# A change to a kernel

A Trainium2 kernel in Tile. Each change is traced through the code before it is run; then its result is given, and at the end why.

## The inputs

From the reference program:

~~~python
D_MODEL = 1024
BATCH = 1
SEQ = 1024
DEPTH = 1
DEC_BATCH = 8
DEC_SEQ = 1
PAST_LEN = 4096
PAGE_SIZE = 128
N_HEADS = 8
HEAD_DIM = 64
D_ATT = N_HEADS * HEAD_DIM
N_IDX_HEADS = 8
IDX_DIM = 64
TOPK_MAX = 256
D_RNN = D_MODEL - D_ATT
N_RNN_BLOCKS = 8
RNN_BLOCK = D_RNN // N_RNN_BLOCKS
CONV_W = 4
LRU_C = 8.0
N_BUCKETS = 32
MAX_DISTANCE = 128
D_FF = 4 * D_MODEL
DN_ALPHA = (2 * DEPTH) ** 0.25
DN_BETA = (8 * DEPTH) ** -0.25
LN_EPS = 1e-5
Q_BLOCK = 128
IN_SIZES = (D_ATT, D_ATT, D_ATT, N_IDX_HEADS * IDX_DIM, IDX_DIM, N_IDX_HEADS, D_RNN, D_RNN)
D_IN = sum(IN_SIZES)
kernel_name = "hymba_dsa_rglru_decoder_step"
_first_inputs = setup_inputs
_narrow_inputs = setup_inputs
~~~

The reference program's inputs, by name, type and shape:

~~~text
x_prompt: float32 [1, 1024, 1024]
x_sample: float32 [8, 1, 1024]
cache_k: float32 [1, 320, 128, 8, 64]
cache_v: float32 [1, 320, 128, 8, 64]
cache_k_idx: float32 [1, 320, 128, 64]
state_h: float32 [1, 8, 512]
state_conv: float32 [1, 8, 3, 512]
page_table: int32 [8, 32]
rel_bias: float32 [32, 8]
w_in: float32 [1, 1024, 3144]
conv_w: float32 [1, 4, 512]
conv_b: float32 [1, 512]
w_a: float32 [1, 8, 64, 64]
b_a: float32 [1, 8, 64]
w_x: float32 [1, 8, 64, 64]
b_x: float32 [1, 8, 64]
lru_lambda: float32 [1, 512]
w_out: float32 [1, 1024, 1024]
ln1_g: float32 [1, 1024]
ln1_b: float32 [1, 1024]
w_up: float32 [1, 1024, 4096]
b_up: float32 [1, 4096]
w_down: float32 [1, 4096, 1024]
b_down: float32 [1, 1024]
ln2_g: float32 [1, 1024]
ln2_b: float32 [1, 1024]
~~~

## The kernel

This version passes the check below. Parts that the changes do not touch are left out, as marked.

~~~python
import math
from contextlib import ExitStack
import numpy as np
import concourse.bass as bass
from concourse import mybir
F32 = mybir.dt.float32
F32R = mybir.dt.float32r
BF = mybir.dt.bfloat16
F16 = mybir.dt.float16
I32 = mybir.dt.int32
U8 = mybir.dt.uint8
U16 = mybir.dt.uint16
AF = mybir.ActivationFunctionType
OP = mybir.AluOpType
AX = mybir.AxisListType
PSUM = bass.MemoryType.PSUM
P = 128
L = 1024
NS = 8
NT = L + NS
D = 1024
KT = 8
H = 8
HD = 64
TOPK = 256
NB = 8
# ... lines 27 to 32 left out
FM = float(np.finfo(np.float32).max)
# ... lines 34 to 97 left out
MOFF = [0]
# ... lines 99 to 137 left out
    for gi, nm in enumerate(("w_a", "w_x")):
# ... lines 139 to 163 left out
def post(r):
# ... lines 165 to 167 left out
    cs = csT.reshape(P, 4, 3, NS).transpose(3, 2, 1, 0).reshape(1, NS, 3, 512)
# ... lines 169 to 178 left out
class Weave:
# ... lines 180 to 183 left out
    SLACK = 0.15
# ... lines 185 to 188 left out
        self.done = {}
        self.slots = {k: [0.0] * n for k, n in slots.items()}
# ... lines 191 to 194 left out
    def fire(self, name):
        self.done[name] = self.now
# ... lines 197 to 199 left out
    def _advance(self, c):
        while True:
            if isinstance(c["wait"], str):
                if c["wait"] not in self.done:
                    return False
                c["ready"] = max(c["ready"], self.done[c["wait"]])
# ... lines 206 to 221 left out
    def run(self, *streams):
        cs = [{"label": lb, "bonus": bo, "gen": g, "ready": 0.0, "wait": None, "cur": None} for lb, bo, g in streams]
        chains = []
        self.free_chains = chains
        while True:
# ... lines 227 to 233 left out
            if not chains:
                if any(c["gen"] is not None for c in cs):
                    raise RuntimeError("blocked on " + ", ".join(f"{c['label']}:{c['wait']}" for c in cs if c["gen"] is not None))
                return
            cand = []
            for ch in chains:
# ... lines 240 to 250 left out
                e, _, tab = e.partition(".")
# ... lines 252 to 256 left out
            _, _, e, t0 = min(cand, key=lambda x: x[3])
            t, ch, e, _ = min((x for x in cand if x[2] == e and x[3] <= t0 + self.SLACK), key=lambda x: (-x[1]["bonus"], x[3]))
# ... lines 259 to 289 left out
def _op(eng, cost, emit=None, acq=(), rel=()):
    return (eng, cost, emit, tuple(acq), tuple(rel))
def _d1(n):
    return 0.07 + n / 960.0
def _d2(n):
    return 0.07 + n / 1920.0
def _dr(n):
    return 0.14 + n / 960.0
def _pe(n):
    return 0.005 + n / 2265.0
def _a(n):
    return 0.09 + n / 1200.0
def _pt(n):
    return 0.17 + n * 2.08e-3
def _ps(n):
    return 0.25 + n * 0.833e-3
def _dma(nbytes):
    return (nbytes / 360e3, 2.0)
def build(tc, I, O, dbg=None, stop=99):
    nc = tc.nc
    ctx = ExitStack()
    V, S, G, T, SY = nc.vector, nc.scalar, nc.gpsimd, nc.tensor, nc.sync
    def split(hi, lo, src, eng_lo=None):
        S.activation(out=hi, in_=src, func=AF.Copy)
        (eng_lo or V).tensor_tensor(out=lo, in0=src, in1=hi.bitcast(F32), op=OP.subtract)
    def dump(name, ap):
        if dbg is not None and name in dbg:
            SY.dma_start(out=dbg[name], in_=ap)
    with ctx:
        ctx.enter_context(tc.manual_schedule())
        p0 = ctx.enter_context(tc.tile_pool(name="p0", bufs=1))
        mm = ctx.enter_context(tc.tile_pool(name="mm", bufs=4, space=PSUM))
        pr = ctx.enter_context(tc.tile_pool(name="pr", bufs=2, space=PSUM))
        uid = [0]
        def nm(s):
            uid[0] += 1
            return f"{s}_{uid[0]}"
        def bank():
            return mm.tile([P, 512], F32, name=nm("bank"), tag="mm")
        def cdma(out, k, rows=P):
# ... lines 330 to 336 left out
        XH = p0.tile([P, KT, NT], F32R, name="XH", tag="XH")
        XL = p0.tile([P, KT, NT], F32R, name="XL", tag="XL")
        p1 = ctx.enter_context(ExitStack())
        p1c = p1.enter_context(tc.tile_pool(name="p1", bufs=1))
# ... lines 341 to 349 left out
        W = Weave(MARK or (lambda *a: None), mm=4, pr=2, t4=3, kf=4, V4=4, raw=2, kp=4, wh=2, wl=2, u2=2, bm=4, qbc=2, mn=4, ml=6, z=12, mv=2, sd=3, rr=4, rx=2, bst=4)
# ... lines 351 to 353 left out
        def C(k, rows=P):
            o, w = _COFF[k]
            return sm[:rows, o:o + w]
        def raw_tile():
            return p0.tile([P, KT, P], F32, name=nm("raw"), tag="raw", bufs=2)
        def g_x():
            def chain(g, c0, n, kp):
# ... lines 361 to 366 left out
                def hi():
                    S.activation(out=XH[:, ks, c0:c0 + n], in_=box["t"], func=AF.Copy)
                def lo():
                    V.tensor_tensor(out=XL[:, ks, c0:c0 + n], in0=box["t"], in1=XH[:, ks, c0:c0 + n].bitcast(F32), op=OP.subtract)
                    if kp == 3:
                        W.fire(f"x{g}")
                    if not g:
                        W.fire(f"x0.{kp}")
# ... lines 375 to 385 left out
        def g_w():
            def chain(i):
# ... lines 388 to 392 left out
                def hi():
                    wh = p1c.tile([P, KT, P], F32R, name=nm("wh"), tag="wh", bufs=2)
                    wl = p1c.tile([P, KT, P], F32R, name=nm("wl"), tag="wl", bufs=2)
                    ws[i] = (wh, wl)
                    S.activation(out=wh, in_=box["r"], func=AF.Copy)
                def lo():
                    wh, wl = ws[i]
                    (V if i < 2 else G).tensor_tensor(out=wl, in0=box["r"], in1=wh.bitcast(F32), op=OP.subtract)
                    W.fire(f"w{i}")
# ... lines 402 to 405 left out
        def group(i, gi, sinks):
            c0, n = GROUPS[gi]
            box = {}
            def mms(k0):
                def f():
                    wh, wl = ws[i]
# ... lines 412 to 431 left out
        def copy(e, out, in_, scale=None):
# ... lines 433 to 456 left out
        def g_proji():
            for t in range(4):
                yield f"w{t}"
                for gi in range(3):
                    if t == 0 and gi:
                        yield f"x{gi}"
                    def hi(eng, gi, c0, n, ps, t=t):
                        m = min(n, L - c0)
                        for e in range(2):
                            S.activation(out=QI[e * 64:e * 64 + 64, 2 * t + e, c0:c0 + m], in_=ps[e * 64:e * 64 + 64, :m], func=AF.Copy)
                    def lo(eng, gi, c0, n, ps, t=t):
                        m = min(n, L - c0)
                        for e in range(2):
                            a, b, h = e * 64, 64 - e * 64, 2 * t + e
                            V.tensor_tensor(out=QI[b:b + 64, h, c0:c0 + m], in0=ps[a:a + 64, :m],
                                            in1=QI[a:a + 64, h, c0:c0 + m].bitcast(F32), op=OP.subtract)
                        if gi == 2:
                            V.tensor_copy(out=qis[:, t, :], in_=ps[:, m:n])
# ... lines 475 to 483 left out
            def alloc():
                kw["k"], kw["w"] = kft("kif"), kft("wif", (8, NT))
            for gi in range(3):
                def s1(eng, gi, c0, n, ps):
                    if gi == 0:
                        alloc()
                    S.activation(out=kw["k"][64:128, c0:c0 + n], in_=ps[64:128, :n], func=AF.Copy)
                    S.activation(out=kw["w"][:, c0:c0 + n], in_=ps[0:8, :n], func=AF.Copy)
                    m = min(n, L - c0)
                    for a in (64, 0):
                        S.activation(out=KI[a:a + 64, 0, c0:c0 + m], in_=kw["k"][64:128, c0:c0 + m], func=AF.Copy)
                def s2(eng, gi, c0, n, ps):
                    m = min(n, L - c0)
                    for a in (64, 0):
                        V.tensor_tensor(out=KI[a:a + 64, 1, c0:c0 + m], in0=kw["k"][64:128, c0:c0 + m],
                                        in1=KI[64:128, 0, c0:c0 + m].bitcast(F32), op=OP.subtract)
                    if gi == 2:
                        V.tensor_copy(out=kis[64:128, :], in_=ps[64:128, m:n])
                        V.tensor_copy(out=kis[0:64, :], in_=ps[64:128, m:n])
                        SY.dma_start(out=O["kiT"], in_=kw["k"][64:128, :])
                        W.fire("ki")
# ... lines 505 to 513 left out
        CUT = {1: (128, 0), 2: (256, 0), 3: (384, 0), 4: (512, 0), 5: (384, 256), 6: (512, 256), 7: (512, 384), 8: (512, 512)}
        def g_idx():
# ... lines 516 to 525 left out
            for qb in range(NB - 1, 1, -1):
                n = (qb + 1) * P
                n0, n1 = CUT[qb + 1]
                for h in range(H):
                    box = {}
                    def mms(box=box, qb=qb, h=h, n0=n0, n1=n1):
                        pt = pr.tile([P, 2, 512], F32, name=nm("pair"), tag="pr")
# ... lines 533 to 540 left out
                    def relu(box=box, n=n, n0=n0, n1=n1):
                        rl = t4("rl", (P, L))
                        box["rl"] = rl
                        pt = box["pt"]
# ... lines 545 to 605 left out
                V.tensor_copy(out=ptb, in_=bx["pb"])
# ... lines 607 to 622 left out
                def f():
                    pc, hf = u // 2, u % 2
                    kp = bx["KB"][u // 2 % 2][:, (u % 2) * 512:(u % 2) * 512 + 512]
                    kps[u] = kp
                    G.indirect_dma_start(out=kp, out_offset=None, in_=I["cki"],
                                         in_offset=bass.IndirectOffsetOnAxis(ap=idx[:, hf, pc:pc + 1], axis=0))
# ... lines 629 to 695 left out
        def MXt():
            if "t" not in mx:
                mx["t"] = p0.tile([P, KT, NT], F32, name="MX", tag="MX")
            return mx["t"]
# ... lines 700 to 738 left out
        def g_rg():
            yield "lam"
            for t in range(4):
# ... lines 742 to 744 left out
                def c1():
# ... lines 746 to 748 left out
                    def f():
                        xc = tl["xc"]
                        V.scalar_tensor_tensor(out=xc[:, :L], in0=xr[:, j:j + L], scalar=cwv[:, t, j:j + 1], in1=xc[:, :L],
                                               op0=OP.mult, op1=OP.add)
                        V.scalar_tensor_tensor(out=xc[:, L:], in0=sc_s[:, t, j, :], scalar=cwv[:, t, j:j + 1], in1=xc[:, L:],
                                               op0=OP.mult, op1=OP.add)
# ... lines 755 to 801 left out
        kf = {}
# ... lines 803 to 810 left out
        def g_proj():
# ... lines 812 to 950 left out
        mk = {}
        ACNT = (5, 4)
        def g_sel():
            I16 = mybir.dt.int16
            Fp, kbp, m32 = (sm1(x, I32, 6) for x in ("Fp", "kbp", "m32"))
            cnt, gp, thr, fl, cq, cp, L1, L2 = (sm1(x, F32, 6) for x in ("cnt", "gp", "thr", "fl", "cq", "cp", "L1", "L2"))
# ... lines 957 to 983 left out
            for i in ALL[::-1]:
                n = (i + 3) * P
                b2 = {}
                def first(i=i):
# ... lines 988 to 1073 left out
        def g_pb():
            for e in ["sidx", "mk"] + [f"rg{t}" for t in range(4)]:
                yield e
            yield [_op("SP", 0.01, open_pb)], 1
        pbc = None
        def open_pb():
# ... lines 1080 to 1082 left out
            pbc = p1.enter_context(tc.tile_pool(name="pb", bufs=1))
            W.fire("pb")
        def pbt(name, shape, dt=F32):
            return pbc.tile(list(shape), dt, name=nm(name))
        def u2(name, shape, dt=F32):
            return pbc.tile(list(shape), dt, name=nm(name), tag="u2", bufs=2,
                            padded_shape=[shape[0], 512] if len(shape) == 2 else None)
        def smb(name, dt=F32, w=1, rows=P):
            return pbc.tile([rows, w], dt, name=nm(name))
        gsc = tc.dram_tile([P, H, 384], F32, name="gsc")
        gtd = tc.dram_tile([H, 384], F32, name="gtd")
        def g_bias():
# ... lines 1095 to 1108 left out
            def s2():
                SY.dma_start(out=gsc, in_=gtd.unsqueeze(0).to_broadcast([P, H, 384]))
                for h in range(H):
                    W.fire(f"gs{h}")
# ... lines 1113 to 1116 left out
        def g_kv():
            def chain(what, b):
                def f():
                    if what == "ck":
                        q_ = pbc.tile([P, 512], F32, name=nm("qbc"), tag="qbc", bufs=2)
                        SY.dma_start(out=q_, in_=qdr[b:b + 1, :].broadcast_to([P, 512]))
                        kgs["q", b] = q_
                    t = p1c.tile([P, 2, 512], F32, name=nm("kg"), tag="wl", bufs=2)
                    for n in range(2):
                        G.indirect_dma_start(out=t[:, n, :], out_offset=None, in_=I[what],
                                             in_offset=bass.IndirectOffsetOnAxis(ap=pbs["row"][:, b, n:n + 1], axis=0))
                    kgs[what, b] = t
# ... lines 1129 to 1135 left out
        def g_sattn():
# ... lines 1137 to 1177 left out
            def rank(b):
                b2 = {}
                def v1():
# ... lines 1181 to 1184 left out
                    cs = slice(b * 32, (b + 1) * 32)
# ... lines 1186 to 1205 left out
            def c1():
# ... lines 1207 to 1223 left out
                def f():
                    bx["ps"] = bank()
                    for j in range(4):
                        T.transpose(bx["ps"][0:8, j * P:(j + 1) * P], src(j), ident)
# ... lines 1228 to 1267 left out
            def kq(b):
                def f():
                    kg, qb_ = kgs["ck", b], kgs.pop(("q", b))
                    G.tensor_tensor(out=kg, in0=kg, in1=qb_.unsqueeze(1).to_broadcast([P, 2, 512]), op=OP.mult)
                def r():
                    kg = kgs.pop(("ck", b))
                    V.tensor_reduce(out=LG[:, b].rearrange("p n h -> p (n h)"), in_=kg.rearrange("p n (h d) -> p (n h) d", d=64),
                                    axis=AX.X, op=OP.add)
                    W.fire(f"lg{b}")
                return [_op("POOL", _pt(1024), f, [], ["qbc"]), _op("DVE", _d1(1024), r, [], ["wl"])]
# ... lines 1278 to 1280 left out
            for b in range(8):
                yield f"lg{b}"
# ... lines 1283 to 1289 left out
            def e1():
                V.tensor_tensor(out=LG.rearrange("p b n h -> p (b n) h"), in0=LG.rearrange("p b n h -> p (b n) h"), in1=bia, op=OP.subtract)
# ... lines 1292 to 1298 left out
            def e3():
                V.scalar_tensor_tensor(out=LP[:, 1, :].rearrange("p (a b) -> p a b", b=8), in0=bx["ps"][:, 0:8].unsqueeze(1).to_broadcast([P, 8, 8]),
                                       scalar=BIG, in1=LP[:, 1, :].rearrange("p (a b) -> p a b", b=8), op0=OP.mult, op1=OP.add)
                for j in range(4):
                    V.tensor_tensor(out=prd[:, 0, j, :], in0=MXt()[:, j, L:NT], in1=ksT[:, j, :], op=OP.mult)
# ... lines 1304 to 1315 left out
            def e5():
# ... lines 1317 to 1319 left out
                V.tensor_tensor(out=nl[:, 1:2], in0=nl[:, 1:2], in1=nl[:, 0:1], op=OP.subtract)
# ... lines 1321 to 1323 left out
            def e6():
                S.activation(out=LS, in_=LS, func=AF.Exp, scale=-1.0, bias=nl[:, 2:3], accum_out=nl[:, 3:4])
# ... lines 1326 to 1329 left out
            yield [_op("DVE", 0.6, e1), _op("PE", 0.1, e2, ["mm"]), _op("DVE", 1.2, e3, [], ["mm"]), _op("PE", 0.5, e4, ["mm"]),
# ... lines 1331 to 1334 left out
            def f1():
                G.memset(on64, 1.0)
# ... lines 1337 to 1339 left out
            def f2():
                bx["PT"] = PT = u2("PT", (P, 2, 4, 32))
                G.memset(PT[:, :, :, 16:32], 0.0)
# ... lines 1343 to 1353 left out
            yield [_op("PE", 0.2, f1, ["mm"]), _op("DVE", 0.4, f2, ["u2"], ["mm"]), _op("PE", 0.1, f3, ["mm"]), _op("DVE", 0.2, f4, [], ["mm"])], 4
            def pvm(b):
                def f():
                    if b % 4 == 0:
                        bx["o"] = bank()
                    vg = kgs.pop(("cv", b))
                    for n in range(2):
                        for j in range(4):
                            T.matmul(bx["o"][32 * j:32 * j + 32, b % 4 * P:(b % 4 + 1) * P], bx["PT"][:, n, j, :], vg[:, n, j * P:(j + 1) * P],
                                     start=(n == 0), stop=(n == 1))
# ... lines 1364 to 1371 left out
            def h3(r):
                def f():
                    for e in range(2):
                        ps = slice(e * 64, (e + 1) * 64)
                        for k in range(4):
                            b = 4 * r + k
                            o = k * P + e * 8 + b
                            V.tensor_tensor(out=MXt()[ps, 0:4, L + b], in0=bx["ps"][ps, o:o + 97:32], in1=PN[ps, :, b], op=OP.add)
                    dump("MXs", MXt()[:, 0:4, L:NT])
                return f
            for r in range(2):
                for b in range(4 * r, 4 * r + 4):
                    yield f"cv{b}"
                    yield [_op("PE", 0.6, pvm(b), [] if b % 4 else ["mm"], ["wl"])], 1
                yield [_op("ACT|DVE", {"ACT": _a(512), "DVE": _d1(512)}, h1, ["u2"], ["mm"]), _op("PE", 0.45, h2, ["mm"], ["u2"]),
                       _op("DVE", 0.6, h3(r), [], ["mm", "u2"] if r else ["mm"])], 3
        sts, bns, left, lgs, rrs = {}, {}, {}, {}, {}
        def ring(j, qb, e):
            return "wh" if ((j * NB + (qb if j < 3 else NB - 1 - qb)) * 2 + e) % 5 in (1, 3) else "t4"
        zsc = tc.dram_tile([2, NT, 512], F32, name="zsc")
# ... lines 1392 to 1398 stand in the diff
                b2["r"] = raw_tile()
                SY.dma_start(out=b2["r"], in_=I["wout"][r].rearrange("p (k m) -> p k m", k=KT))
                b2["f"] = b2["r"].rearrange("p k m -> p (k m)")
            def l1():
                S.activation(out=hi(), in_=b2["f"], func=AF.Copy)
            def l2(eng):
                (V if eng == "DVE" else G).tensor_tensor(out=lo(), in0=b2["f"], in1=hi().bitcast(F32), op=OP.subtract)
                W.fire(ev)
            return [_op("SP", 0.06, l0, ["raw"]), _op("DMA", _dma(524288)), _op("ACT", _a(1024), l1), _op("DVE|POOL", {"DVE": _d1(1024), "POOL": _pt(1024)}, l2, [], ["raw"])]
# ... lines 1408 to 1414 stand in the diff
                yield "fill0" if hf else "proj"
                for j in range(2):
                    stacks(j)
# ... lines 1418 to 1424 stand in the diff
        NT4 = 2
        def g_fill():
            def chain(hf, i):
                c0, n = TILES[i]
                tag = "t4" if hf == 0 and i < NT4 else "kf"
                b2 = {}
                def ld():
                    b2["o"] = t4("zo", tag=tag, bufs=3 if tag == "t4" else 4)
                    SY.dma_start(out=b2["o"][:n, 0:512], in_=I["x"][c0:c0 + n, hf * 512:(hf + 1) * 512])
                def sh():
                    b2["t"] = p1c.tile([P, TW], F32R, name=nm("ms"), tag=tag, bufs=3 if tag == "t4" else 4)
                    b2["h"] = b2["t"][:, 0:512].rearrange("p (k c) -> p k c", k=4)
                    b2["l"] = b2["t"][:, 512:1024].rearrange("p (k c) -> p k c", k=4)
                    S.activation(out=b2["h"][:, :, :n], in_=MXt()[:, 4:8, c0:c0 + n], func=AF.Copy)
                def sl(eng):
                    (V if eng == "DVE" else G).tensor_tensor(out=b2["l"][:, :, :n], in0=MXt()[:, 4:8, c0:c0 + n],
                                                             in1=b2["h"][:, :, :n].bitcast(F32), op=OP.subtract)
# ... lines 1442 to 1449 stand in the diff
                    if i == 8:
                        W.fire(f"fill{hf}")
                def ev():
                    o = b2["o"][:n, 0:512]
                    V.scalar_tensor_tensor(out=o, in0=o, scalar=ALPHA, in1=b2["ps"][:n, :], op0=OP.mult, op1=OP.add)
                def st():
                    SY.dma_start(out=zsc[hf, c0:c0 + n, :], in_=b2["o"][:n, 0:512])
                return [_op("SP", 0.06, ld, [tag]), _op("ACT", _a(4 * n), sh, [tag]), _op("DVE|POOL", {"DVE": _d1(4 * n), "POOL": _pt(4 * n)}, sl),
                        _op("PE", 12 * _pe(512), m, ["mm"], [tag]), _op("DVE", _d1(512), ev, [], ["mm"]),
                        _op("SP", 0.06, st), _op("DMA", _dma(n * 2048), None, [], [tag])]
            for hf in range(2):
                for q in range(2):
                    yield f"wr{hf}{q}"
                for i in range(9):
                    yield chain(hf, i), 4, B_FILL[hf * 3 + i // 3]
        used = {}
        B_ST = (1.05, 6.0, 1.15, 2.5)
        B_FILL = (5.5, 1.2, 5.5, 3.0, 5.5, 3.35)
        B_WR = (5.5, -2.0)
# ... lines 1469 to 1573 stand in the diff
                        rrs[j, qb] = pbc.tile([P, 2], F32, name=nm("rr"), tag="rr", bufs=4)
# ... lines 1575 to 1584 stand in the diff
                        V.tensor_tensor_reduce(out=lg[:, 0:far], in0=pf[:, 0:far], in1=mk["t"][:, MOFF[qb]:MOFF[qb] + far],
                                               scale=1.0, scalar=mn[:, 0:1], op0=OP.add, op1=OP.min, accum_out=mn[:, 1:2])
# ... lines 1587 to 1595 stand in the diff
                    last = q4 + 4 > qb
                    def tr(q4=q4, c=c):
                        b2["tp", q4] = bank()
                        for s_ in range(c):
                            T.transpose(b2["tp", q4][:, s_ * P:(s_ + 1) * P], b2["lg"][:, (q4 + s_) * P:(q4 + s_ + 1) * P], ident)
                    def ev(eng, q4=q4, c=c, last=last):
                        copy(eng, b2["lg"][:, q4 * P:(q4 + c) * P], b2["tp", q4][:, :c * P])
                        if last:
                            W.fire(f"p{j}{qb}{e}")
# ... lines 1605 to 1617 stand in the diff
                b2 = {}
                def rc():
                    b2["rx"] = pbc.tile([P, P], F32, name=nm("rx"), tag="rx", bufs=2)
                    V.reciprocal(out=rrs[j, qb], in_=rrs[j, qb])
                def rb(eng):
                    copy(eng, b2["rx"].rearrange("p (e d) -> p e d", e=2), rrs[j, qb].unsqueeze(2).to_broadcast([P, 2, HD]))
                def rm():
                    b2["po"] = bank()
                    T.matmul(b2["po"][:, P:2 * P], b2["rx"], ident, start=True, stop=True)
                def rs(eng):
                    copy(eng, b2["rx"], b2["po"][:, P:2 * P])
                def pvm():
                    po = b2["po"]
                    for sb in range(qb + 1):
                        for e in range(2):
                            h = 2 * j + e
                            T.matmul(po[e * HD:(e + 1) * HD, 0:P], VV[sb // 2][:, sb % 2, h * HD:(h + 1) * HD],
                                     lgs[j, qb, e][:, sb * P:(sb + 1) * P], start=(sb == 0), stop=(sb == qb))
                def fin():
                    V.tensor_tensor(out=MXt()[:, j, qb * P:(qb + 1) * P], in0=b2["po"][:, 0:P], in1=b2["rx"], op=OP.mult)
                return [_op("DVE", 0.08, rc, ["rx"]), _op("ACT|DVE", {"ACT": 0.2, "DVE": 0.2}, rb, [], ["rr"]), _op("PE", 0.33, rm, ["mm"]), _op("ACT|DVE", {"ACT": 0.2, "DVE": 0.2}, rs),
                        _op("PE", 0.27 * (qb + 1), pvm, [], [ring(j, qb, e) for e in range(2)]), _op("DVE", 0.2, fin, [], ["mm", "rx"])]
            for j in range(4):
                for qb in (range(NB) if j < 3 else range(NB - 1, -1, -1)):
                    for e in range(2):
                        yield f"p{j}{qb}{e}"
                    yield chain(j, qb), 1, B_PV[j]
# ... lines 1645 to 1651 stand in the diff
        if stop <= 4:
            return
        p2 = ctx.enter_context(tc.tile_pool(name="p2", bufs=1))
        X1H = p2.tile([P, KT, NT], F32R, name="X1H")
        X1L = p2.tile([P, KT, NT], F32R, name="X1L")
        eps = p2.tile([P, 1], F32, name="eps")
        V.memset(eps, EPS)
        zt = {}
        def zt_(name, dt=F32):
            return p2.tile([P, 512], dt, name=nm(name), tag="z", bufs=12)
        def mlt(name, shape, dt=F32):
            return p2.tile(list(shape), dt, name=nm(name), tag="ml", bufs=6, padded_shape=[P, 512] if len(shape) == 2 else None)
        def norm_ops(box, halves, rows, acq=(), rel=()):
            def f1():
                bst = p2.tile([P, 2, 6], F32, name=nm("bst"), tag="bst", bufs=4)
                box["mv"] = p2.tile([P, 2], F32, name=nm("mv"), tag="mv", bufs=2)
                for g in range(2):
                    V.bn_stats(out=bst[:rows, g, :], in_=halves(g))
                V.bn_aggr(out=box["mv"][:rows], in_=bst[:rows])
            def f2():
                box["sd"] = p2.tile([P, 2], F32, name=nm("sd"), tag="sd", bufs=3)
                S.activation(out=box["sd"][:rows, 0:1], in_=box["mv"][:rows, 1:2], func=AF.Sqrt, bias=eps[:rows])
            def f3():
                sd, mv = box["sd"], box["mv"]
                V.reciprocal(out=sd[:rows, 0:1], in_=sd[:rows, 0:1])
                V.scalar_tensor_tensor(out=sd[:rows, 1:2], in0=mv[:rows, 0:1], scalar=-1.0, in1=sd[:rows, 0:1], op0=OP.mult, op1=OP.mult)
            return [_op("DVE", 1.4, f1, ["mv"]), _op("ACT.sqrt", 0.25, f2, ["sd"]), _op("DVE", 0.27, f3, [], ["mv"])]
        def g_out():
            def chain(i):
                c0, n = TILES[i]
                b2 = {}
                def ld(hf):
                    def f():
                        zt[hf, i] = zt_("z")
                        SY.dma_start(out=zt[hf, i][:n], in_=zsc[hf, c0:c0 + n, :])
                        W.fire(f"zz{hf}{i}")
                    return f
                def sh():
                    b2["h"] = mlt("mh", (P, 4, P), F32R)
                    S.activation(out=b2["h"][:, :, :n], in_=MX[:, 0:4, c0:c0 + n], func=AF.Copy)
                def sl():
                    b2["l"] = mlt("ml", (P, 4, P), F32R)
                    V.tensor_tensor(out=b2["l"][:, :, :n], in0=MX[:, 0:4, c0:c0 + n], in1=b2["h"][:, :, :n].bitcast(F32), op=OP.subtract)
                    W.fire(f"os{i}")
                def m(hf):
                    def f():
                        b2["ps", hf] = ps = bank()
                        for k in range(4):
                            r, cs = hf * 2 + k // 2, slice((k % 2) * 512, (k % 2 + 1) * 512)
                            T.matmul(ps[:n, :], b2["h"][:, k, :n], sts[0][:, r, cs], start=(k == 0), stop=False)
                            T.matmul(ps[:n, :], b2["h"][:, k, :n], sts[0][:, 4 + r, cs], start=False, stop=False)
                            T.matmul(ps[:n, :], b2["l"][:, k, :n], sts[0][:, r, cs], start=False, stop=(k == 3))
                        if hf:
                            W.fire(f"om{i}")
                    return f
                def v(hf):
                    def f():
                        z = zt[hf, i]
                        V.tensor_tensor(out=z[:n], in0=z[:n], in1=b2["ps", hf][:n, :], op=OP.add)
                        W.fire(f"z{hf}{i}")
                    return f
                e = 12 * _pe(512)
                lz = [[_op("SP", 0.06, ld(hf), ["z"]), _op("DMA", _dma(n * 2048))] for hf in range(2)]
                sp = [_op("ACT", _a(4 * n), sh, ["ml"]), _op("DVE", _d1(4 * n), sl, ["ml"])]
                mm_ = [[_op("PE", e, m(hf), ["mm"], ["ml", "ml"] if hf else []), _op("DVE", _d1(512), v(hf), [], ["mm"])] for hf in range(2)]
                return lz, sp, mm_
            chs = [chain(i) for i in range(9)]
# ... lines 1719 to 1734 left out
        def g_ln1():
            def chain(i):
                c0, n = TILES[i]
                b2 = {}
                def a1():
                    for g in range(2):
                        z = zt[g, i][:n]
                        S.activation(out=z, in_=z, func=AF.Identity, scale=b2["sd"][:n, 0:1], bias=b2["sd"][:n, 1:2])
                def t1():
                    b2["tp"] = pr.tile([P, 2, 512], F32, name=nm("pair"), tag="pr")
# ... lines 1745 to 1747 left out
                def x1(eng):
                    def f():
                        if eng == "DVE":
                            b2["x1"] = [mlt("x1", (P, 4, P)) for _ in range(2)]
                        tv = b2["tp"].rearrange("p a (m q) -> p (a m) q", q=P)
                        for m in range(0 if eng == "DVE" else 1, 8, 2):
                            g_, b_ = pv("ln1g")[:, m:m + 1], pv("ln1b")[:, m:m + 1]
                            if eng == "ACT":
                                S.activation(out=b2["x1"][m // 4][:, m % 4, :n], in_=tv[:, m, :n], func=AF.Identity, scale=g_, bias=b_)
                            else:
                                V.tensor_scalar(out=b2["x1"][m // 4][:, m % 4, :n], in0=tv[:, m, :n], scalar1=g_, scalar2=b_, op0=OP.mult, op1=OP.add)
                    return f
                def hi():
                    for q in range(2):
                        S.activation(out=X1H[:, q * 4:q * 4 + 4, c0:c0 + n], in_=b2["x1"][q][:, :, :n], func=AF.Copy)
                def lo():
                    for q in range(2):
                        V.tensor_tensor(out=X1L[:, q * 4:q * 4 + 4, c0:c0 + n], in0=b2["x1"][q][:, :, :n],
                                        in1=X1H[:, q * 4:q * 4 + 4, c0:c0 + n].bitcast(F32), op=OP.subtract)
                    W.fire(f"x1_{i}")
                def al():
                    for q in range(2):
                        G.tensor_scalar(out=MX[:, q * 4:q * 4 + 4, c0:c0 + n], in0=b2["x1"][q][:, :, :n], scalar1=ALPHA, scalar2=1.0,
                                        op0=OP.mult, op1=OP.mult)
                    W.fire(f"mx{i}")
                return norm_ops(b2, lambda g: zt[g, i][:n], n) + [
                    _op("ACT", 1.41, a1, [], ["sd"]), _op("PE", 0.9, t1, ["pr"], ["z", "z"]), _op("DVE", 1.22, x1("DVE"), ["ml", "ml"]),
                    _op("ACT", 1.33, x1("ACT"), [], ["pr"]), _op("ACT", _a(1024), hi), _op("DVE", _d1(1024), lo),
                    _op("POOL", _ps(1024), al, [], ["ml", "ml"])]
# ... lines 1777 to 1785 left out
        def g_mlw():
            def chain(c, i):
                b2 = {}
                def l0():
# ... lines 1790 to 1792 left out
                    src = I["wup"][2 * c + i] if i < 2 else I["wdown"][2 * c + i - 2]
# ... lines 1794 to 1815 left out
        def g_mlp():
            def up(c, gi, f):
                c0, n = (GROUPS if c < NCH - 1 else LAST)[gi]
                b2 = {}
                def m():
# ... lines 1821 to 1823 left out
                    for k in range(KT):
                        wh = wt[:, 2 * f, k * P:(k + 1) * P]
                        wl = wt[:, 2 * f + 1, k * P:(k + 1) * P]
# ... lines 1827 to 1843 left out
            def down(c, gi, m):
                c0, n = (GROUPS if c < NCH - 1 else LAST)[gi]
                b2 = {}
                def mm_():
                    ps = bank()
                    b2["ps"] = ps
                    for f in range(2):
                        wh = wts[c][:, 4 + 2 * f, m * P:(m + 1) * P]
                        wl = wts[c][:, 5 + 2 * f, m * P:(m + 1) * P]
# ... lines 1853 to 1898 left out
        def g_ln2(part):
            E4, E5 = "DVE|POOL", "DVE|DVE"
            def chain(i, gi):
# ... lines 1902 to 1905 left out
                def tm(q):
                    def f():
# ... lines 1908 to 1911 left out
                        cs = slice(q * 512, (q + 1) * 512)
                        for f in range(2):
                            hh, hl = hid[c, gi, f]
                            wh, wl = wts[c][:, 4 + 2 * f, cs], wts[c][:, 5 + 2 * f, cs]
# ... lines 1916 to 1923 left out
                    def f():
                        if q == 0:
                            b2["bst"] = p2.tile([P, 2, 6], F32, name=nm("bst"), tag="bst", bufs=4)
                            b2["tp"] = pr.tile([P, 2, 512], F32, name=nm("pair"), tag="pr")
                        for m in range(4):
                            T.transpose(tp(q)[:n, m * P:(m + 1) * P], MX[:, q * 4 + m, c0:c0 + n], ident)
                    return f
                def st(q):
                    def f():
                        V.bn_stats(out=b2["bst"][:n, q, :], in_=tp(q)[:n, :])
                        if q:
                            b2["mv"] = p2.tile([P, 2], F32, name=nm("mv"), tag="mv", bufs=2)
                            V.bn_aggr(out=b2["mv"][:n], in_=b2["bst"][:n])
                    return f
                def a1(q):
                    def f():
                        b2["y"] = late["t"][:, 2 + i % 6, 0:D]
                        S.activation(out=b2["y"][:n, q * 512:(q + 1) * 512], in_=tp(q)[:n, :], func=AF.Identity,
                                     scale=b2["sd"][:n, 0:1], bias=b2["sd"][:n, 1:2])
                    return f
                def aff(q, r):
                    def f(eng):
                        cs = slice(q * 512, (q + 1) * 512)
                        y = b2["y"][:n, cs]
                        (G if eng == "POOL" else V).tensor_tensor(out=y, in0=y, in1=late["t"][:n, r, cs], op=OP.add if r else OP.mult)
                        if r:
                            SY.dma_start(out=O["y"][c0:c0 + n, cs], in_=y)
# ... lines 1951 to 1953 left out
                if gi in TM:
                    last = c0 + n == sum(LAST[gi])
                    first = [_op("PE", 2.5, tm(0), ["mm", "bst"]), _op("DVE", 0.6, st(0))]
                    ops = [_op("PE", 2.5, tm(1), ["mm"], ["z"] * 4 if last else [])]
                else:
                    first = [_op("PE", 0.45, t1(0), ["pr", "bst"]), _op("DVE", 0.6, st(0))]
                    ops = [_op("PE", 0.45, t1(1))]
                ops += [_op("DVE", 0.8, st(1), ["mv"], ["bst"])] + norm_ops(b2, None, n)[1:] + [
                    _op("ACT", 0.66, a1(0), [], ["mm"] if gi in TM else []), _op("ACT", 0.66, a1(1), [], ["mm" if gi in TM else "pr", "sd"])]
# ... lines 1963 to 1967 left out
            for gi, (g0, gn) in enumerate(LAST):
                cs = []
# ... lines 1970 to 1978 left out
                if gi in TM:
# ... lines 1980 to 1985 left out
                    for i in tiles:
                        first, ops = chain(i, gi)
# ... lines 1988 to 1999 left out
        gz, gs, gm = g_out()
        W.run(("mlw", 0.3, g_mlw()), ("out", 1.3, gz), ("out", 3.0, gs), ("out", 1.5, gm), ("ln1", 2.3, g_ln1()), ("mlp", -0.45, g_mlp()), ("ln2", 0.35, g_ln2(0)), ("ln2", 0.35, g_ln2(1)))
_INS = ["x", "xT", "win", "wout", "wup", "wdown", "bd", "pv", "ln2", "rb", "rbT", "ck", "cv", "cki", "pt", "consts"]
def kernel(**inputs):
# ... lines 2004 to 2008 left out
    I, O, arrays = {}, {}, {}
    for name in _INS:
        a = arr[name]
        arrays["in_" + name] = a
        I[name] = nc.dram_tensor("in_" + name, a.shape, mybir.dt.from_np(a.dtype), kind="ExternalInput").ap()
# ... lines 2014 to 2019 left out
~~~

## The check

Each version is built for the chip and then run in the instruction-level simulator with its race detector on. The run must end, and the outputs must be finite and agree with the reference within bounds. A version can fail by a data race, a semaphore race, a deadlock, NaN or inf, wrong values, a read of memory that it has not written, or a refusal by the build. The simulator fills memory that was never written with NaN and refuses most reads of bytes that still belong to an earlier tile. Tile gives a tile its slot at its first write; tiles of one tag take their slots in the order in which the code first writes them, while other ready work may be reordered; a deadlock over slots is found when the kernel is built.

## Change 1, to the kernel above

~~~diff
--- before.py
+++ after.py
@@ -1392,7 +1392,7 @@
         TILES = [(i * P, P) for i in range(8)] + [(L, NS)]
         def stacks(j):
             if j not in sts:
-                sts[j] = sts[j - 2] if j > 1 else p0.tile([P, 8, NT], F32R, name=nm("st"), tag=("XH", "XL")[j])
+                sts[j] = p0.tile([P, 8, NT], F32R, name=nm("st"), tag=("XH", "XL")[j])
         def wchain(r, hi, lo, ev):
             b2 = {}
             def l0():
@@ -1408,7 +1408,7 @@
         def g_wr():
             yield "w24"
             for hf in range(2):
-                cs = [wchain(hf * 4 + 2 + q, lambda q=q: sts[0][:, 6 + q, 0:1024], lambda q=q: sts[1][:, 6 + q, 0:1024], f"wr{hf}{q}")
+                cs = [wchain(hf * 4 + 2 + q, lambda q=q: sts[0][:, 4 + q, 0:1024], lambda q=q: sts[0][:, 6 + q, 0:1024], f"wr{hf}{q}")
                       for q in range(2)]
                 for c in cs:
                     yield c[:2], 2
@@ -1418,7 +1418,7 @@
                 for c in cs:
                     yield c[2:], 1, B_WR[hf]
         def g_wo():
-            yield "qk2"
+            yield "qk0"
             yield "fill1"
             for r in range(4):
                 yield wchain(r // 2 * 4 + r % 2, lambda r=r: sts[0][:, r, 0:1024], lambda r=r: sts[0][:, 4 + r, 0:1024], f"wo{r}"), 1
@@ -1442,8 +1442,8 @@
                 def m():
                     b2["ps"] = ps = bank()
                     for k in range(4):
-                        wh = sts[0][:, 6 + k // 2, (k % 2) * 512:(k % 2 + 1) * 512]
-                        wl = sts[1][:, 6 + k // 2, (k % 2) * 512:(k % 2 + 1) * 512]
+                        wh = sts[0][:, 4 + k // 2, (k % 2) * 512:(k % 2 + 1) * 512]
+                        wl = sts[0][:, 6 + k // 2, (k % 2) * 512:(k % 2 + 1) * 512]
                         T.matmul(ps[:n, :], b2["h"][:, k, :n], wh, start=(k == 0), stop=False)
                         T.matmul(ps[:n, :], b2["h"][:, k, :n], wl, start=False, stop=False)
                         T.matmul(ps[:n, :], b2["l"][:, k, :n], wh, start=False, stop=(k == 3))
@@ -1469,105 +1469,109 @@
         B_AT = (2.45, 2.45, 2.45, 2.45)
         B_PV = (6.2, 4.05, 4.2, 3.2)
         B_SA = (3.75, 1.75)
+        def slot(j, i):
+            return sts[1 if j else 0][:, i + (4 if j == 2 else 0)]
         def g_stack():
-            def chains(j, e, c0, c1, cnt):
-                h = 2 * j + e
-                a, b = e * 64, 64 - e * 64
+            def chains(j, c0, c1, cnt):
                 n = c1 - c0
-                src = kf[j][a:a + 64, c0:c1]
-                qsrc = MXt()[a:a + 64, j, c0:c1]
+                src = kf[j][:, c0:c1]
+                qsrc = MXt()[:, j, c0:c1]
                 def t(i):
-                    return sts[j][:, i, c0:c1]
+                    return slot(j, i)[:, c0:c1]
                 def done():
                     cnt[0] += 1
                     if cnt[0] == 4:
-                        W.fire(f"st{j}{e}{c0}")
+                        W.fire(f"st{j}{c0}")
                 def use():
                     used[j] = used.get(j, 0) + 1
-                    if used[j] == 8:
+                    if used[j] == 2:
                         W.slots["kf"].append(W.now)
-                def alloc():
-                    stacks(j)
-                def bnew():
-                    if j not in bns:
-                        bns[j] = pbc.tile([P, 2, 256], F32, name=nm("bn"), tag="bn", bufs=2)
-                def s0():
-                    bnew()
-                    SY.dma_start(out=bns[j][:, e, :], in_=bass.AP(tensor=gsc.tensor, offset=gsc[0, h].offset + 127, ap=[[H * 384 - 1, P], [1, 256]]))
-                def s1():
-                    alloc()
-                    S.activation(out=t(2 * e)[a:a + 64], in_=src, func=AF.Copy)
-                def s2():
-                    V.tensor_tensor(out=t(2 * e + 1)[a:a + 64], in0=src, in1=t(2 * e)[a:a + 64].bitcast(F32), op=OP.subtract)
-                    use()
-                def s3():
-                    S.activation(out=t(4 + e)[a:a + 64], in_=qsrc, func=AF.Copy)
-                def dup(eng, i, src_):
-                    out = t(i)[b:b + 64]
-                    if eng == "ACT":
-                        S.activation(out=out, in_=src_, func=AF.Copy)
-                    elif eng == "POOL":
-                        G.tensor_scalar(out=out, in0=src_, scalar1=1.0, scalar2=1.0, op0=OP.mult, op1=OP.mult)
-                    else:
-                        V.tensor_copy(out=out, in_=src_)
-                    done()
-                def s4(eng):
-                    dup(eng, 2 * e, src)
-                    use()
-                def s5():
-                    V.tensor_tensor(out=t(4 + e)[b:b + 64], in0=qsrc, in1=t(4 + e)[a:a + 64].bitcast(F32), op=OP.subtract)
-                    done()
-                def s6(eng):
-                    dup(eng, 2 * e + 1, t(2 * e + 1)[a:a + 64].bitcast(F32))
-                res = [[_op("ACT", _a(n), s1), _op("DVE", _d1(n), s2), _op("DVE|ACT", {"DVE": _d2(n), "ACT": _a(n)}, s6)],
-                       [_op("POOL|ACT", {"POOL": _ps(n), "ACT": _a(n)}, s4)],
-                       [_op("ACT", _a(n), s3), _op("DVE", _d1(n), s5)]]
+                def s0(e):
+                    def f():
+                        if j not in bns:
+                            bns[j] = pbc.tile([P, 2, 256], F32, name=nm("bn"), tag="bn", bufs=2)
+                        SY.dma_start(out=bns[j][:, e, :], in_=bass.AP(tensor=gsc.tensor, offset=gsc[0, 2 * j + e].offset + 127, ap=[[H * 384 - 1, P], [1, 256]]))
+                    return f
+                def hi(i, src_):
+                    return lambda: S.activation(out=t(i), in_=src_, func=AF.Copy)
+                def lo(i, src_):
+                    def f():
+                        V.tensor_tensor(out=t(i), in0=src_, in1=t(i - 1).bitcast(F32), op=OP.subtract)
+                        done()
+                        if i == 1:
+                            use()
+                    return f
+                res = [[_op("ACT", _a(n), hi(0, src)), _op("DVE", _d1(n), lo(1, src))],
+                       [_op("ACT", _a(n), hi(2, qsrc)), _op("DVE", _d1(n), lo(3, qsrc))]]
                 if c0 == 0:
-                    res.insert(0, [_op("SP", 0.1, s0), _op("DMA", _dma(131072), done)])
+                    for e in range(2):
+                        res.insert(e, [_op("SP", 0.1, s0(e)), _op("DMA", _dma(131072), done)])
                 else:
-                    cnt[0] = 1
+                    cnt[0] = 2
                 return res
             yield "pb"
             for j in range(4):
-                if j >= 2:
-                    yield f"qk{j - 2}"
-                first = []
+                if j == 3:
+                    yield "qk1"
                 for e in range(2):
                     yield f"gs{2 * j + e}"
-                    cs = chains(j, e, 0, 256, [0])
-                    yield cs[0], 1
-                    first += cs[1:]
+                first = chains(j, 0, 256, [0])
+                for e in range(2):
+                    yield first[e], 1
                 for e in ("q", "k", "proj"):
                     yield e
-                for ch in first:
+                if not j:
+                    stacks(0)
+                    stacks(1)
+                for ch in first[2:]:
                     yield ch, 1, B_ST[0 if j else 1]
-                for e in range(2):
-                    for ch in chains(j, e, 256, L, [0]):
-                        yield ch, 1, B_ST[2 if j else 3]
+                for ch in chains(j, 256, L, [0]):
+                    yield ch, 1, B_ST[2 if j else 3]
+        pts, bms = {}, {}
+        def g_qk():
+            def chain(j, qb):
+                n = (qb + 1) * P
+                n0, n1 = CUT[qb + 1]
+                near = min(256, n)
+                def bias(e):
+                    def f():
+                        bm = pbc.tile([P, 256], F32, name=nm("bm"), tag="bm", bufs=4)
+                        G.tensor_tensor(out=bm[:, 256 - near:], in0=bns[j][:, e, 256 - near:],
+                                        in1=mk["t"][:, MOFF[qb + 1] - near:MOFF[qb + 1]], op=OP.add)
+                        bms[j, qb, e] = bm
+                    return f
+                def qk():
+                    ts = [pr.tile([P, 2, 512], F32, name=nm("pair"), tag="pr") for _ in range(2 if n1 else 1)]
+                    pts[j, qb] = ts
+                    for ci, (s0, sn) in enumerate(((0, n0), (n0, n1))):
+                        if sn:
+                            for r in range(4):
+                                for e in range(2):
+                                    rows = slice(e * 64, e * 64 + 64)
+                                    out = ts[e][:, ci, :sn] if n1 else ts[0][:, e, :sn]
+                                    T.matmul(out, slot(j, 2 + r // 2)[rows, qb * P:(qb + 1) * P], slot(j, r % 2)[rows, s0:s0 + sn],
+                                             start=(r == 0), stop=(r == 3))
+                    left[j] = left.get(j, 8) - 1
+                    if not left[j]:
+                        W.fire(f"qk{j}")
+                    W.fire(f"qk{j}{qb}")
+                return [_op("POOL", _pt(near), bias(0), ["bm"]), _op("POOL", _pt(near), bias(1), ["bm"]),
+                        _op("PE", sum(4 * _pe(max(x, 256)) for x in (n0, n1) if x), qk, ["pr"] * (2 if n1 else 1))]
+            yield "v"
+            for j in range(4):
+                for qb in (range(NB) if j < 3 else range(NB - 1, -1, -1)):
+                    yield f"st{j}0"
+                    if qb > 1:
+                        yield f"st{j}256"
+                    yield chain(j, qb), 2, B_AT[j]
         def g_att():
             def chain(j, qb, e):
                 n = (qb + 1) * P
-                n0, n1 = CUT[qb + 1]
+                n1 = CUT[qb + 1][1]
                 tag = ring(j, qb, e)
                 near = min(256, n)
                 far = n - near
                 b2 = {}
-                def bias():
-                    b2["bm"] = pbc.tile([P, 256], F32, name=nm("bm"), tag="bm", bufs=4)
-                    G.tensor_tensor(out=b2["bm"][:, 256 - near:], in0=bns[j][:, e, 256 - near:],
-                                    in1=mk["t"][:, MOFF[qb + 1] - near:MOFF[qb + 1]], op=OP.add)
-                def qk():
-                    st = sts[j]
-                    pt = pr.tile([P, 2, 512], F32, name=nm("pair"), tag="pr")
-                    b2["pt"] = pt
-                    for ci, (s0, sn) in enumerate(((0, n0), (n0, n1))):
-                        if sn:
-                            for r in range(2):
-                                T.matmul(pt[:, ci, :sn], st[:, 4 + e, qb * P:(qb + 1) * P], st[:, 2 * e + r, s0:s0 + sn],
-                                         start=(r == 0), stop=(r == 1))
-                    left[j] = left.get(j, 16) - 1
-                    if not left[j]:
-                        W.fire(f"qk{j}")
                 def logits():
                     lg = p1c.tile([P, L], F32, name=nm("lg"), tag=tag, bufs=2 if tag == "wh" else 3, padded_shape=[P, L if tag == "wh" else TW])
                     if (j, qb) not in rrs:
@@ -1575,10 +1579,15 @@
                     lgs[j, qb, e] = lg
                     mn = pbc.tile([P, 4], F32, name=nm("mn"), tag="mn", bufs=4)
                     b2["lg"], b2["mn"] = lg, mn
-                    pt = b2["pt"]
-                    pf = pt.rearrange("p a b -> p (a b)")
-                    nsrc = pt[:, 1, 0:256] if n == 640 else pf[:, far:n]
-                    V.tensor_tensor_reduce(out=lg[:, far:n], in0=nsrc, in1=b2["bm"][:, 256 - near:], scale=1.0, scalar=FM,
+                    bm = bms.pop((j, qb, e))
+                    if n1:
+                        pt = pts[j, qb][e]
+                        pf = pt.rearrange("p a b -> p (a b)")
+                        nsrc = pt[:, 1, 0:256] if n == 640 else pf[:, far:n]
+                    else:
+                        pf = pts[j, qb][0][:, e, :]
+                        nsrc = pf[:, far:n]
+                    V.tensor_tensor_reduce(out=lg[:, far:n], in0=nsrc, in1=bm[:, 256 - near:], scale=1.0, scalar=FM,
                                            op0=OP.add, op1=OP.min, accum_out=mn[:, 0:1])
                     b2["m"] = mn[:, 0:1]
                     if far:
@@ -1587,9 +1596,7 @@
                         b2["m"] = mn[:, 1:2]
                 def ex():
                     S.activation(out=b2["lg"][:, :n], in_=b2["lg"][:, :n], func=AF.Exp, scale=-1.0, bias=b2["m"], accum_out=rrs[j, qb][:, e:e + 1])
-                ops = [_op("POOL", _pt(near), bias, ["bm"]),
-                       _op("PE", sum(2 * _pe(max(x, 256)) for x in (n0, n1) if x), qk, ["pr"]),
-                       _op("DVE", _dr(near) + (_dr(far) if far else 0), logits, [tag, "mn"] + (["rr"] if e == 0 else []), ["pr", "bm"]),
+                ops = [_op("DVE", _dr(near) + (_dr(far) if far else 0), logits, [tag, "mn"] + (["rr"] if e == 0 else []), ["bm"] + (["pr"] if n1 or e else [])),
                        _op("ACT.exp", 0.28 + n / 1200.0, ex, [], ["mn"])]
                 for q4 in range(0, qb + 1, 4):
                     c = min(4, qb + 1 - q4)
@@ -1605,13 +1612,10 @@
                     ops.append(_op("PE", 0.11 * c, tr, ["mm"]))
                     ops.append(_op("ACT|DVE", {"ACT": _a(c * P), "DVE": _d1(c * P)}, ev, [], ["mm"]))
                 return ops
-            yield "v"
             for j in range(4):
                 for qb in (range(NB) if j < 3 else range(NB - 1, -1, -1)):
+                    yield f"qk{j}{qb}"
                     for e in range(2):
-                        yield f"st{j}{e}0"
-                        if qb > 1:
-                            yield f"st{j}{e}256"
                         yield chain(j, qb, e), 1, B_AT[j]
         def g_pv():
             def chain(j, qb):
@@ -1645,7 +1649,7 @@
         W.run(("w", 5.55, g_w()), ("x", 7.5, g_x()), ("projI", 8.0, g_warm()), ("projI", 3.0, g_proji()), ("idx", 2.15, g_idx()), ("sIdx", 3.3, g_sidx()),
               ("sIdx", -1.4, g_fetch()), ("lam", 1.0, g_lam()), ("rg", 3.0, g_rg()), ("sSel", 2.55, g_ssel()), ("sel", 1.0, g_sel()),
               ("qkv", 0.0, g_proj()), ("pb", 9.0, g_pb()), ("bias", 0.0, g_bias()), ("stack", 3.5, g_stack()), ("wout", 0.35, g_wr()), ("wout", 0.85, g_wo()), ("fill", 6.0, g_fill()),
-              ("sAttn", 0.6, g_sattn()), ("sAttn", 1.9, g_kv()), ("attn", 2.95, g_att()), ("attn", 4.2, g_pv()))
+              ("sAttn", 0.6, g_sattn()), ("sAttn", 1.9, g_kv()), ("attn", 2.95, g_qk()), ("attn", 2.95, g_att()), ("attn", 4.2, g_pv()))
         MX = MXt()
         dump("MX", MX)
         p1.close()
~~~

### Trace

1. The diff, hunk by hunk.
   - `stacks`: only `sts[0]` (tag XH) and `sts[1]` (tag XL) exist; the alias `sts[j - 2]` is gone.
   - `g_wr`: high and low weights move to planes 4..7 of `sts[0]`.
   - `g_wo`: waits on `qk0` instead of `qk2`.
   - `g_fill` `m`: reads planes 4..7 of `sts[0]`.
   - `slot`, `g_stack`: four planes per j over all 128 partitions, with new event names `st{j}{c0}`. The wait on `qk{j-2}` for j ≥ 2 becomes a wait on `qk1` for j = 3 only. `use` counts to 2.
   - `g_qk`: a new stream holding the bias on POOL and the scores on PE, with tags bm and pr.
   - `g_att`: reads `pts` and `bms`, gated by `qk{j}{qb}`.
   - `W.run`: the new stream is added.

2. Planes. `slot` gives j=0 → `sts[0][0..3]`, j=1 → `sts[1][0..3]`, j=2 → `sts[1][4..7]`, j=3 → `sts[1][0..3]`. Weights take `sts[0][4..7]`. Does j=3 overwrite j=1 early? `yield "qk1"` fires after all eight qb of j=1 have their matmuls emitted, so the overwrite is traced after the reads and Tile orders the WAR. `g_wo` writes `sts[0][r]` (j=0's planes) after `qk0`, and `sts[0][4 + r]` after `fill1`, when the fill matmuls have been emitted. These places hold.

3. Score arithmetic. Plane 0 is k hi, 1 k lo, 2 q hi, 3 q lo. r = 0..3 pairs (2,0), (2,1), (3,0), (3,1): hi·hi, hi·lo, lo·hi, lo·lo over 64 rows. The old stacked 128-row form gave the same four products. `lo` reads `t(i - 1)`: plane 0 for i=1, plane 2 for i=3, both written by `hi` in the same chain. The values agree.

4. PSUM. With e=0 on rows 0..63 and e=1 on rows 64..127, two row tiles run side by side, and the Trainium skill's PSUM page forbids different row tiles in one bank at once. For n1 = 0 the outputs are `ts[0][:, e, :sn]`; each e slice is 512 fp32 = 2 KiB, one bank. For n1 > 0 they are `ts[e][:, ci, :sn]`, separate tiles. No bank is shared between row tiles, and each accumulation group has its own bank. `logits` reads the same places: `pts[j, qb][e]` or `[0][:, e, :]`.

5. Slots of pr. For qb ≥ 4, `CUT[qb + 1]` has n1 > 0, so `qk` takes both of the two pr slots. Could a later one-pair chain, such as (3,3), overtake (3,4) and hold one for ever? With (3,5) holding two bm and (3,4) two, (3,3) gets its second bm only when (3,5)'s second `logits` releases it. That same op releases the second pr, so (3,4) is ready at that instant, while (3,3) still has a POOL bias to run. The full pick rule is left out, but nothing printed makes (3,3) win.

6. Counts. For c0 = 0: two DMA `done` calls plus `lo(1)` and `lo(3)` make 4, so `st{j}0` fires. For c0 = 256: the start of 2 plus 2 makes 4. `use` runs at i == 1 for both ranges, giving 2, after the last read of `kf[j]`. `left` starts at 8, one per qb. pr is released once for n1 = 0 (at e = 1) and twice otherwise. All match.

7. Removed waits. The old `yield f"qk{j - 2}"` stood before the bn load as well as before the plane writes. `bns[j] = pbc.tile([P, 2, 256], F32, name=nm("bn"), tag="bn", bufs=2)` has two slots: j=0 and j=1 take both, and j=2 must reuse the slot of `bns[0]`. Is that reuse still held back until the readers of `bns[0]` have been emitted? The readers are `bias(0)` and `bias(1)` in `g_qk`, `in0=bns[j][:, e, 256 - near:]`, for j=0 and qb = 0..7. For j=3, `qk1` covers `bns[1]`. For j=2 there is no wait at all except `gs4` and `gs5`, which `s2` of `g_bias` fires together with `gs0`. The Weave slots list names bm, mn, rr, rx, but no bn, so `_op("SP", 0.1, s0(e))` acquires nothing.

8. When is `s0` for j=2 emitted? `g_stack` reaches it after the j=1 chains. Those cost about 4 × 0.9 µs on ACT and about 4 × 1.1 µs on DVE per j, and need neither `v` nor attention. Bias (0,7) comes late: bm has 4 slots, two per qb, so it waits for the `logits` of (0,5). The DVE logits of j=0 alone take roughly 14 µs. The stack bonuses 1.05 and 1.15 are below attention's 2.45, but a bonus decides only within `SLACK = 0.15`. So the SP load of `bns[2]` very probably precedes several j=0 bias ops in emission order.

9. Consequence. Tile gives `bns[2]` its slot at its first write, that DMA, and the slot frees only after every accessor of `bns[0]`, bias (0,7) on POOL included. Under `tc.manual_schedule()` the SP queue stands at this DMA, and every SP DMA emitted after it waits too.

10. Does bias (0,7) need a later SP DMA? Candidates emitted in that stretch:
   - the fill load `SY.dma_start(out=b2["o"][:n, 0:512], ...)`, which `ev` on DVE consumes; DVE is in order, so the logits of j=0 behind that `ev` stall, their bm is not released, and bias (0,7) cannot start;
   - the `qbc` load in `g_kv`, which `kq` on POOL consumes ahead of the bias;
   - the raw `wout` load, which `l1` on ACT consumes ahead of the Exp ops.

   Fill has eighteen chains, and g_wr's hf=1 loads come after `fill0`, so such loads overlap attention of j=0. Any one closes a ring: SP waits on POOL bias (0,7), which waits on bm, which waits on DVE logits, which wait on `ev`, which waits on SP. The old wait on `qk0` put all readers before the load and so prevented it.

11. Remaining places. `kf[j]` is indexed when `chains` is called, as before. `stacks(0)` and `stacks(1)` run after `proj`, before any `slot` call. The bias reads SBUF only on POOL, which is legal. `hi` and `lo` start all operands at partition 0. No space grows.

12. Weighing. Arithmetic, banks, planes and counts hold. The one fault is the second use of the two-slot bn tag without the wait that ordered it. Since Tile protects the bytes, it would show as a cycle of waits rather than a race or stale data. It depends on the emission order, whose rule is partly left out: if the j=2 load happened to fall after bias (0,7), or nothing needed SP meanwhile, the version would pass. The forecast is a deadlock over slots found at the build.

Verdict before the run: it deadlocks (chance of passing: 30 in 100).

### Result

The version deadlocked.

~~~text
DeadlockException: Deadlock detected!
Tile bn_546_4691 (needed by I-4692, InstDMACopy from kernel.py::1493) is waiting for a slot of tag 'bn' of pool 'pb' (bufs=2); all of that tag's slots are held by bn_476_4047, bn_540_4669.
If the tiles on a line above must be live at the same time, raise bufs= for their tag or give some of them another tag.
  line 2020, in kernel: with _tile.TileContext(nc) as tc:
~~~

## Trying a fix

Step 7 found this: `bn_546_4691` is `bns[2]`, I-4692 its first load, and `bn_476_4047` and `bn_540_4669` are `bns[0]` and `bns[1]` in the two slots. The load needs `qk0`; placed after the plane chains, the wait leaves those chains early and adds no bytes.

~~~diff
--- before.py
+++ after.py
@@ -1517,6 +1517,7 @@
                     yield f"gs{2 * j + e}"
                 first = chains(j, 0, 256, [0])
-                for e in range(2):
-                    yield first[e], 1
+                if j != 2:
+                    for e in range(2):
+                        yield first[e], 1
                 for e in ("q", "k", "proj"):
                     yield e
@@ -1528,4 +1529,8 @@
                 for ch in chains(j, 256, L, [0]):
                     yield ch, 1, B_ST[2 if j else 3]
+                if j == 2:
+                    yield "qk0"
+                    for e in range(2):
+                        yield first[e], 1
         pts, bms = {}, {}
         def g_qk():
~~~

`qk0` fires only after all eight j=0 chains, whose bias ops precede their scores, so the slot's readers are emitted before the load. The j=0 scores need nothing of j=2, hence no new ring. `st20` still counts two lows and two loads; it merely fires after `st2256`. No space is added. The remaining risk is a later slot fault, perhaps in bm or pr, that the first deadlock hid; it weighs less than the evidence for this cure. Chance of passing: 77 in 100.

The patched version passed the check.

The run confirms that the load order was the fault; the patched version was not run on a chip. The patch cures the fault. It gives up the early `bn` load for j=2, and with it an early `st20`; the plane chains keep their freedom. The forecast's "it merely fires after `st2256`" rests on the left-out chain limit. For j=3 the printed `yield "qk1"` already stands before the load.

## Why change 1 failed

The deciding rule is in the message: when all of a tag's slots are held, one must be freed before a further tile's first write. A slot is freed only after every accessor of its tile. Before the change, the wait on `qk0` kept the first load of `bns[2]` behind every reader of `bns[0]`, since each chain of j=0 lists its bias op ahead of its scores; the slots list of `Weave` holds nothing for `bn`.

On a chip. The build stops while the instructions are being ordered, so no program exists and nothing reaches a chip.

The trace in hindsight. Step 7 decided it: two `bn` slots, no wait for j=2. The message settles that the j=2 load came too early, left as very probable in step 8.

Step 8 is false on cost: "about 4 × 0.9 µs on ACT and about 4 × 1.1 µs on DVE per j". With `_a` and `_d1` at n = 256 and 768, twice each, the sums are about 2.07 µs and 2.41 µs; the correction strengthens the step.

Step 10 is false in "g_wr's hf=1 loads come after `fill0`": `yield c[:2], 2` stands before `yield "fill0" if hf else "proj"`, so the loads precede that wait.

Which SP DMA closes the ring in step 10 is a guess that neither the message nor the pass of the patched version confirms; steps 5 and 8 lean on a pick rule that is only partly printed.

To carry over. When a change drops or narrows a wait because one buffer no longer needs it, list every write that the wait held back, the first writes of new tiles included, and check that each still has the order it needs; here the plane writes for j=2 were safe, since they go to planes that no other j uses, but the two-slot `bn` tag relied on the same wait on `qk0`.
